# A change to a kernel

A Trainium2 kernel in Tile. Each change is traced through the code before it is run; then its result is given, and at the end why.

## The inputs

From the reference program:

~~~python
D_MODEL = 2048
BATCH = 1
SEQ = 512
DEPTH = 1
D_SSM = D_MODEL // 2
SSM_GROUP = 16
N_SSM_GROUPS = D_SSM // SSM_GROUP
SSM_STATE = 64
D_ATT = D_MODEL - D_SSM
N_HEADS = 16
N_KV_HEADS = 4
HEAD_DIM = D_ATT // N_HEADS
GQA = N_HEADS // N_KV_HEADS
KV_DIM = N_KV_HEADS * HEAD_DIM
ROT_DIM = HEAD_DIM // 4
ROPE_THETA = 500000.0
CMP_BLOCK = 32
CMP_STRIDE = 16
CMP_HIDDEN = 2 * HEAD_DIM
SEL_BLOCK = 64
N_SELECT = 16
WINDOW = 512
Q_BLOCK = 128
D_FF = 5632
CONV_WIDTH = 3
NORM_EPS = 1e-6
NEG_BIG = -1e30
DT_MIN = 1e-3
DT_MAX = 1e-1
IN_SPLITS = (D_SSM, D_ATT, KV_DIM, KV_DIM, KV_DIM, KV_DIM, KV_DIM, KV_DIM, 3 * N_HEADS)
D_IN = sum(IN_SPLITS)
kernel_name = 'hymba_s5_nsa_convffn_block'
_first_inputs = setup_inputs
_narrow_inputs = setup_inputs
~~~

The reference program's inputs, by name, type and shape:

~~~text
x: float32 [1, 512, 2048]
c: float32 [1, 2048]
w_ada: float32 [1, 2048, 12288]
b_ada: float32 [1, 12288]
g_mix_norm: float32 [1, 2048]
w_in: float32 [1, 2048, 3632]
lam_re: float32 [1, 64, 64]
lam_im: float32 [1, 64, 64]
log_dt: float32 [1, 64]
b_re: float32 [1, 64, 64, 16]
b_im: float32 [1, 64, 64, 16]
c_re: float32 [1, 64, 16, 64]
c_im: float32 [1, 64, 16, 64]
d_skip: float32 [1, 64, 16]
w_glu: float32 [1, 1024, 1024]
b_glu: float32 [1, 1024]
pe_k: float32 [1, 32, 64]
w1_k: float32 [1, 2048, 128]
w2_k: float32 [1, 128, 64]
pe_v: float32 [1, 32, 64]
w1_v: float32 [1, 2048, 128]
w2_v: float32 [1, 128, 64]
g_ssm_out: float32 [1, 1024]
g_nsa_out: float32 [1, 1024]
w_out: float32 [1, 2048, 2048]
g_ffn_norm: float32 [1, 2048]
w_up: float32 [1, 2048, 11264]
conv_w: float32 [1, 3, 11264]
conv_b: float32 [1, 11264]
w_down: float32 [1, 5632, 2048]
g_final: float32 [2048]
~~~

## The kernel

This version passes the check below. Parts that the changes do not touch are left out, as marked.

~~~python
import math
from contextlib import ExitStack
import numpy as np
import concourse.bass as bass
import concourse.tile as tile
from concourse import mybir
from concourse._compat import with_exitstack
F32 = mybir.dt.float32
F32R = mybir.dt.float32r
I32 = mybir.dt.int32
AF = mybir.ActivationFunctionType
ALU = mybir.AluOpType
PSUM = bass.MemoryType.PSUM
DRAM = bass.MemoryType.DRAM
P = 128
D = 2048
S = 512
KT = D // P
D_HALF = 1024
D_FF = 5632
NFF = D_FF // P
HD = 64
NCMP = 31
ROT = 16
EPS = 1e-6
BIG = 1e30
MAGIC = 12582912.0
LN2_HI = 0.693145751953125
LN2_LO = 1.42860682030941723212e-6
PI2_A = 6.28125
PI2_B = float(np.float32(np.round((2 * math.pi - PI2_A) * 2**19) / 2**19))
PI2_C = 2 * math.pi - PI2_A - PI2_B
V_BADA, V_GMIX, V_GFFN, V_GFIN, V_GSSM, V_GNSA, V_BGLU = 0, 96, 112, 128, 144, 152, 160
NV = 168
C_ID, C_T31, C_INVD, C_INVH, C_INVH4, C_SGN, C_NSGN, C_GRP, C_CHN, C_COS, C_SIN = (
    0, 192, 193, 194, 195, 196, 197, 198, 206, 334, 846)
NC_ = 1358
ADA = [2, 2, 3, 3, 2, 2, 3, 3, 2, 2, 2, 3, 2, 2, 2, 3]
CVB = 3
M_K, M_C = 0, 512
NM = 640
class Held:
    def __init__(self, engine, hold):
        self.engine, self.hold = engine, hold
    def __getattr__(self, name):
        def issue(*args, **kw):
            i = getattr(self.engine, name)(*args, **kw)
            self.hold(i)
            return i
        return issue
class Block:
    def __init__(self, ctx, tc, a):
        self.ctx, self.tc, self.a = ctx, tc, a
        self.nc = tc.nc
        self.V, self.A, self.T = tc.nc.vector, tc.nc.scalar, tc.nc.tensor
    def split(self, src, hi, lo, scale=None):
        if scale is None:
            return self.A.copy(hi, src), self.V.tensor_sub(lo, src, hi.bitcast(F32))
        else:
            self.A.activation(hi, src, AF.Copy, scale=scale)
            self.V.scalar_tensor_tensor(lo, src, scale, hi.bitcast(F32), op0=ALU.mult, op1=ALU.subtract)
    def weights(self, src, out=None, first=None):
        res = []
        with self.tc.high_priority():
            raw = self.wp.tile([P, 2048], F32, name="wr", bufs=2)
            self.nc.sync.dma_start(raw, src)
            for h in range(2):
                if out is None:
                    hi = self.wp.tile([P, 8, P], F32R, name="wh", bufs=2)
                    lo = self.wp.tile([P, 8, P], F32R, name="wl", bufs=2)
# ... lines 71 to 77 left out
    def mm3(self, ps, w, x, start, stop):
        (wh, wl), (xh, xl) = w, x
        self.T.matmul(ps, wh, xh, start=start, stop=False)
        self.T.matmul(ps, wh, xl, start=False, stop=False)
        self.T.matmul(ps, wl, xh, start=False, stop=stop)
    def ada(self, sec, kt, out, pool=None, bufs=None, late=False):
        if pool is None:
            t = self.wp.tile([P, 2048], F32, name="wr", bufs=2)
        else:
            t = pool.tile([P, 2048], F32, name="adw", bufs=bufs)
        if out.shape[-1] == 2:
# ... lines 89 to 94 left out
            return load
        load = (self.nc.gpsimd if sec == 4 and not late and kt > 1 else self.nc.sync).dma_start(t, self.a["wada"][sec, kt])
        if late:
            self.after([load], self.heads)
# ... lines 99 to 101 left out
    def after(self, insts, first):
        for i in insts:
            self.tc.add_manual_dep(i.ins, first.ins.name, mybir.DependencyInfo(
                mybir.DependencyClass.NoSync, mybir.DependencyReason.DATA), reason="order")
    def vec(self, i, n=1):
        return self.vecs[:, i:i + n]
    def cst(self, i, n=1):
        return self.cons[:, i:i + n]
    def rms(self, acc, inv_col, ps_pool, tag, bufs, n=4):
        p1 = ps_pool.tile([P, 4, P], F32, name=tag, bufs=bufs).rearrange("p a b -> p (a b)")
        for j in range(n):
            self.T.matmul(p1[:, j:j + 1], acc[:, P * j:P * j + P], self.cst(inv_col), start=True, stop=True)
        v = self.cp.tile([P, 4], F32, name="rms_v", bufs=2)
        self.rms_eps = self.V.tensor_scalar(v[:, 0:n], p1[:, 0:n], EPS, None, op0=ALU.add)
        r = self.cp.tile([P, 4], F32, name="rms_r", bufs=2)
        self.rms_pow = self.nc.gpsimd.tensor_tensor(r[:, 0:n], v[:, 0:n], self.mhalf.to_broadcast([P, n]), op=ALU.pow)
        p2 = ps_pool.tile([P, 4, P], F32, name=tag, bufs=bufs).rearrange("p a b -> p (a b)")
# ... lines 119 to 122 left out
    def setup(self):
        nc, tc, a, ctx = self.nc, self.tc, self.a, self.ctx
        self.cp = ctx.enter_context(tc.tile_pool(name="cp", bufs=1))
        self.wp = ctx.enter_context(tc.tile_pool(name="wp", bufs=1))
        self.dp = ctx.enter_context(tc.tile_pool(name="dp", bufs=1, space=DRAM))
        cp = self.cp
        self.vecs = cp.tile([P, 176], F32, name="vecs")[:, 0:NV]
        self.cons = cp.tile([P, 336], F32, name="cons")
        self.ident = self.cons[:, C_ID:C_ID + P]
        self.mhalf = cp.tile([P, 16], F32, name="mhalf")[:, 0:1]
        nc.vector.memset(self.mhalf, -0.5)
        self.mod = cp.tile([P, 6, KT], F32, name="mod")
        self.mad = cp.tile([P, 6, KT], F32, name="mad")
        d = self.dp
        self.u_d = d.tile([8, 8, P, 64], F32, name="u_d")
        self.z_d = d.tile([8, P, 8, 64], F32, name="z_d")
        self.k_s = d.tile([8, 16, 15 * P], F32, name="k_s")
        self.qk_d = d.tile([3, HD * 8, 2, S], F32, name="qk_d")
        self.c_d = d.tile([2, 2 * P, S], F32, name="c_d")
        self.sh_d = d.tile([1, D], F32, name="sh_d")
        self.x_d = d.tile([P, KT, S], F32, name="x_d")
        self.x2_d = d.tile([P, KT, S], F32, name="x2_d")
        self.a_d = d.tile([P, NFF, S], F32, name="a_d")
        self.v_d = d.tile([4, P, S], F32, name="v_d")
    def late(self, pool):
        nc = self.nc
        self.gates = pool.tile([P, 4, 48], F32, name="gates")
        self.kch = pool.tile([P, 4, 32], F32R, name="kch")
        self.kcl = pool.tile([P, 4, 32], F32R, name="kcl")
        self.vc = pool.tile([64, 4, 2, HD], F32R, name="vc")
        for t in (self.kch, self.kcl, self.vc):
            nc.gpsimd.memset(t.bitcast(F32), 0.0)
    def slices(self, src, kt):
        raw = self.wp.tile([P, 2080], F32, name="wr", bufs=2)[:, 0:1024].rearrange("p (k m) -> p k m", m=P)
        wh = self.wp.tile([P, 8, P], F32R, name="wh", bufs=2)
        wl = self.wp.tile([P, 8, P], F32R, name="wl", bufs=2)
        n = 8 if kt else 2
        for k in range(0, 8, n):
            x = slice(k, k + n)
            self.nc.sync.dma_start(raw[:, x], src[kt].rearrange("p (k m) -> p k m", m=P)[:, x])
            self.split(raw[:, x], wh[:, x], wl[:, x])
        return wh, wl
    def phase_a(self, hh, hl, tab, ps):
        nc, tc, a, V, A, T = self.nc, self.tc, self.a, self.V, self.A, self.T
        m, b = self.mod, self.mad
        with ExitStack() as st:
            pa = st.enter_context(tc.tile_pool(name="pa", bufs=1))
            pw = st.enter_context(tc.tile_pool(name="pw", bufs=1, side="right"))
            xq = [pa.tile([P, 4, S], F32, name=f"x{q}") for q in range(4)]
            xt = [xq[k // 4][:, k % 4] for k in range(KT)]
            rb = pa.tile([P, S], F32, name="rb")
# ... lines 174 to 183 left out
            acc = pa.tile([P, S], F32, name="acc")
            us = []
            with tc.tile_pool(name="s5p", bufs=1) as pp:
                pu = [ps.tile([P, S], F32, name="b", bufs=8) for _ in range(8)]
                for kt in range(KT):
                    asc = pa.tile([P, 2], F32, name="asc", bufs=4)
# ... lines 190 to 205 left out
                    if kt % 4 == 1:
                        sq = pw.tile([P, 2048], F32, name="adw", bufs=3).rearrange("p (a s) -> p a s", a=4)
# ... lines 208 to 214 left out
                    for i in range(8):
                        self.mm3(pu[i], (wh[:, i], wl[:, i]), (hh[kt], hl[kt]), kt == 0, kt == KT - 1)
                        if kt == KT - 1:
                            with tc.high_priority():
                                us.append(tab.tile([P, 8, 64], F32, name=f"hl{8 + i}"))
# ... lines 220 to 224 left out
            pk = [ps.tile([P, S], F32, name="b", bufs=8) for _ in range(8)]
            for kt in range(KT):
                ash = pa.tile([P, 1], F32, name="ash", bufs=4)
# ... lines 228 to 230 left out
                if kt >= 8:
                    hl[kt] = tab.tile([P, S], F32R, name=f"hl{kt}")
# ... lines 233 to 235 left out
                if kt == 4:
                    self.rot = tab.tile([P, 2, S], F32, name="rot")
                    nc.sync.dma_start(self.rot.rearrange("p a s -> p (a s)"), a["cons"][:, C_COS:])
                if kt == 1:
                    zero = pa.tile([P, 112], F32, name="zero")
# ... lines 241 to 252 left out
            def tmp(n):
                return pw.tile([P, 2048], F32, name="adw", bufs=3)[:, 0:S * n].rearrange("p (a s) -> p a s", s=S)
            for i in range(4):
                p = pk[i]
                if i == 0:
                    q, t = (pa.tile([P, 8, 64], F32, name="modt", bufs=2).rearrange("p a b -> p (a b)")
# ... lines 259 to 267 left out
    def modulate(self, x, gain, shift, rb, hi, lo, pool, t=None):
        if t is None:
            t = pool.tile([P, 8, 64], F32, name="modt", bufs=2).rearrange("p a b -> p (a b)")
        self.V.scalar_tensor_tensor(t, x, gain, rb, op0=ALU.mult, op1=ALU.mult)
        self.A.activation(hi, t, AF.Identity, bias=shift)
        return self.V.scalar_tensor_tensor(lo, t, shift, hi.bitcast(F32), op0=ALU.add, op1=ALU.subtract)
    def ada_rest(self, sec, kt, pool=None, bufs=2, late=False):
        acc = self.cp.tile([P, 1], F32, name="adac", bufs=4)
        self.ada(sec, kt, acc, pool, bufs, late)
        self.ada_out(sec, kt, acc)
    def ada_load(self, sec, kt, pool, bufs):
        t = pool.tile([P, 2048], F32, name="adw", bufs=bufs)
        self.nc.gpsimd.dma_start(t, self.a["wada"][sec, kt])
        return sec, kt, t
    def ada_row(self, sec, kt, t):
        acc = self.cp.tile([P, 1], F32, name="adac", bufs=4)
        self.V.scalar_tensor_tensor(t, t, 1.0, self.silc, op0=ALU.mult, op1=ALU.mult, accum_out=acc)
        self.ada_out(sec, kt, acc)
    def ada_out(self, sec, kt, acc):
        o = self.mod[:, sec, kt:kt + 1]
        if sec == 4:
            self.V.scalar_tensor_tensor(o, acc, self.vec(V_GFFN + kt), self.mad[:, sec, kt:kt + 1],
                                        op0=ALU.mult, op1=ALU.add)
        else:
            self.V.tensor_add(o, acc, self.mad[:, sec, kt:kt + 1])
    def s5_prep(self, pool, W):
        nc, tc, V = self.nc, self.tc, self.nc.gpsimd
        sgn, nsgn = self.cst(C_SGN), self.cst(C_NSGN)
        vin = W.tile([P, 3, 64], F32, name="vin")
        nc.gpsimd.dma_start(vin, self.a["s5v"])
        with tc.high_priority(-100000):
            n = [0]
            def t(shape=(P, 64), dt=F32, name=None):
                n[0] += 1
                return W.tile(list(shape), dt, name=name or f"sp{n[0]}")
            def stt(out, x, c, y, op0, op1):
                w = t(name="stt")
                V.tensor_scalar(w, x, c, None, op0=op0)
                V.tensor_tensor(out, w, y, op=op1)
# ... lines 307 to 342 left out
            def dbl(s, v):
                w, s2, v2 = t(name="dw"), t(), t()
                V.tensor_scalar(w, v, -1.0, 1.0, op0=ALU.mult, op1=ALU.add)
                stt(s2, s, 2.0, w, op0=ALU.mult, op1=ALU.mult)
                stt(v2, s, 2.0, s, op0=ALU.mult, op1=ALU.mult)
                return s2, v2
# ... lines 349 to 352 left out
            PR = pool.tile([P, 9, 64], F32, name="s5PR")
            PI = pool.tile([P, 9, 64], F32, name="s5PI")
# ... lines 355 to 358 left out
            def cmul(oR, oI, aR, aI, bR, bI, tm):
                V.tensor_mul(oR, aR, bR)
                V.tensor_mul(tm, aI, bI)
                V.tensor_sub(oR, oR, tm)
                V.tensor_mul(oI, aR, bI)
                V.tensor_mul(tm, aI, bR)
                V.tensor_add(oI, oI, tm)
            def bc(ap, m):
                return ap.unsqueeze(1).to_broadcast([P, m, 64])
            def square(m):
                cmul(PR[:, 8 - 2 * m:8 - m], PI[:, 8 - 2 * m:8 - m], PR[:, 8 - m:8], PI[:, 8 - m:8],
                     bc(PR[:, 8 - m], m), bc(PI[:, 8 - m], m), tmp[:, :m])
            square(1)
        yield
        V = Held(V, lambda i: self.after([i], self.rms_pow))
        with tc.high_priority(-100000):
# ... lines 375 to 383 left out
            fr = pool.tile([P, 64], F32, name="s5fr")
            fi = pool.tile([P, 64], F32, name="s5fi")
# ... lines 386 to 394 left out
            r8 = pool.tile([P, 64], F32, name="s5r8")
# ... lines 396 to 399 left out
            CB = pool.tile([P, 8, 64], F32, name="s5CB")
            SB = pool.tile([P, 8, 64], F32, name="s5SB")
            CA, SA = t((P, 8, 64)), t((P, 8, 64))
            CH = pool.tile([P, 4, 64], F32, name="s5CH")
            SH = pool.tile([P, 4, 64], F32, name="s5SH")
            c8 = t()
            V.tensor_scalar(c8, v8, -1.0, 1.0, op0=ALU.mult, op1=ALU.add)
            def powers(C, Sn, c, s):
                V.memset(C[:, 0], 1.0)
                V.memset(Sn[:, 0], 0.0)
                V.tensor_copy(C[:, 1], c)
                V.tensor_copy(Sn[:, 1], s)
                cmul(C[:, 2], Sn[:, 2], C[:, 1], Sn[:, 1], C[:, 1], Sn[:, 1], tmp[:, 0])
                cmul(C[:, 3], Sn[:, 3], C[:, 2], Sn[:, 2], C[:, 1], Sn[:, 1], tmp[:, 0])
                ec, es = t(), t()
                cmul(ec, es, C[:, 2], Sn[:, 2], C[:, 2], Sn[:, 2], tmp[:, 0])
                cmul(C[:, 4:8], Sn[:, 4:8], C[:, 0:4], Sn[:, 0:4], bc(ec, 4), bc(es, 4), tmp[:, :4])
                return ec, es
# ... lines 418 to 435 left out
    def s5_loads(self, o, W):
        nc, a = self.nc, self.a
        bc = W.tile([P, 2, 2, 8, 16], F32, name="s5bc", bufs=2)
        nc.sync.dma_start(bc, a["s5bc"][:, o])
        U = W.tile([P, 8, 64], F32, name="s5U", bufs=2)
        nc.sync.dma_start(U, self.u_d[o].rearrange("l (i g) j -> (l i) g j", g=8))
        return U, bc
    def s5_octet(self, o, Tb, W, ps):
        nc, V, A, T, a = self.nc, self.V, self.A, self.T, self.a
        g0 = 8 * o
        G = slice(g0, g0 + 8)
        hp = self.tc.high_priority
        U, bc = self.s5_next
        SS = W.tile([P, 8, 66], F32, name="s5SS")
        V.memset(SS[:, :, 0:1], 0.0)
        bx, cx = bc[:, 0], bc[:, 1]
        def b16(x):
            return x.unsqueeze(2).to_broadcast([P, 8, 16])
        bb = W.tile([P, 2, 8, 16], F32, name="s5bb")
        tb = W.tile([P, 2, 8, 16], F32, name="s5tb")
# ... lines 456 to 463 left out
        def kbc(tab, n):
            return tab[:, 9 - n:, G].rearrange("p k g -> p g k").unsqueeze(3).to_broadcast([P, 8, n, 16])
        def gbc(x, n):
            return x.unsqueeze(2).to_broadcast([P, 8, n, 16])
        w1 = W.tile([P, 8, 9, 16], F32, name="s5bg", bufs=3)[:, :, :8]
        tm = W.tile([P, 8, 9, 16], F32, name="s5bg", bufs=3)
# ... lines 470 to 472 left out
        TT = W.tile([P, 8, 9, 16], F32, name="s5TT", bufs=2)
        tm2 = W.tile([P, 8, 9, 16], F32, name="s5bg", bufs=3)
# ... lines 475 to 477 left out
        C = W.tile([P, 8, 8, 8], F32, name="s5C", bufs=2)
        Sn = W.tile([P, 8, 8, 8], F32, name="s5S", bufs=2)
        def ab(tab):
            return tab[:, :, G].rearrange("p a g -> p g a").unsqueeze(3).to_broadcast([P, 8, 4, 8])
        def ba(tab):
            return tab[:, :, G].rearrange("p b g -> p g b").unsqueeze(2).to_broadcast([P, 8, 4, 8])
        Ch, Sh = C[:, :, 0:4], Sn[:, :, 0:4]
        tc1 = W.tile([P, 8, 8, 8], F32, name="s5x", bufs=4)[:, :, 0:4]
# ... lines 486 to 488 left out
        tc2 = W.tile([P, 8, 8, 8], F32, name="s5x", bufs=4)[:, :, 0:4]
# ... lines 490 to 498 left out
        d0 = W.tile([P, 8, 64], F32, name="s5x", bufs=4)
        A.copy(d0, Tb["r8"][:, G].unsqueeze(2).to_broadcast([P, 8, 64]))
        V.memset(d0[:, :, 0:1], 0.0)
        W1 = W.tile([P, 8, P], F32, name="s5W1")
        with hp():
            for q in range(2):
                p = ps.tile([P, 4, P], F32, name="tp", bufs=2)
# ... lines 506 to 508 left out
        Kt = W.tile([P, 8, 9 * 16], F32, name="s5bg", bufs=3).rearrange("p a b -> p (a b)")
        Kt = Kt[:16, 0:1024].rearrange("p (g x) -> p g x", g=8)
        with hp():
            for q in range(2):
                p = ps.tile([P, 4, P], F32, name="tp", bufs=2)
# ... lines 514 to 517 left out
        dd = W.tile([16, 16, 8], F32, name="s5dd")
# ... lines 519 to 521 left out
        w3 = W.tile([P, 8, P], F32, name="s5w3")
        src = self.k_s[o]
        nc.gpsimd.dma_start(w3, bass.AP(src.tensor, src.offset, [[16, 8], [15 * P, 16], [15 * 16, 8], [1, P]]))
        bu = W.tile([P, 2], F32, name="bu", bufs=2)
        for h in range(2):
            wt = W.tile([P, 1024], F32, name="s5wt")
# ... lines 528 to 530 left out
        bg = W.tile([P, 8], F32, name="bg", bufs=2)
        V.tensor_add(bu[:, 0:1], bu[:, 0:1], bu[:, 1:2])
        V.tensor_scalar(bg, self.cst(C_GRP, 8), bu[:, 0:1], None, op0=ALU.mult)
        ub = W.tile([P, 8], F32, name="ub", bufs=2)
        with hp():
            p = ps.tile([P, S], F32, name="acc", bufs=4)
# ... lines 537 to 540 left out
        with hp():
            E = ps.tile([P, S], F32, name="acc", bufs=4)
            for g in range(8):
                T.matmul(E[:, 64 * g:64 * g + 64], W1[:, g], U[:, g], start=True, stop=True)
            E2 = W.tile([P, S], F32, name="s5x", bufs=4)
            A.copy(E2[0:64], E[64:P])
            A.copy(E2[64:P], E[0:64])
        z0 = W.tile([P, S], F32, name="s5x", bufs=4)
        z1 = W.tile([P, S], F32, name="s5x", bufs=4)
        z2 = W.tile([P, S], F32, name="s5x", bufs=4)
# ... lines 551 to 554 left out
        with hp():
            z3 = ps.tile([P, S], F32, name="acc", bufs=4)
            T.matmul(z3, self.cst(C_ID + 64, P), z2, start=True, stop=True)
        z4 = W.tile([P, S], F32, name="s5x", bufs=4)
        z5 = W.tile([P, S], F32, name="s5x", bufs=4)
# ... lines 560 to 562 left out
        with hp():
            Y = ps.tile([P, S], F32, name="acc", bufs=4)
# ... lines 565 to 568 left out
            zz = W.tile([P, 8, 64], F32, name="s5x", bufs=4)
            A.activation(zz.rearrange("p g j -> p (g j)"), Y, AF.Gelu_apprx_tanh)
            nc.gpsimd.dma_start(self.z_d[o].rearrange("(h g) l j -> l h g j", g=8), zz)
    def proj(self, i, hh, hl, ps):
        w = self.weights(self.a["wp"][i])
        p = ps.tile([P, S], F32, name="mm", bufs=2)
        for k in range(KT):
            wh, wl = w[k // 8]
            self.mm3(p, (wh[:, k % 8], wl[:, k % 8]), (hh[k], hl[k]), k == 0, k == KT - 1)
        return p
    def rope(self, p, q, t, co, si, half):
        V = self.V
        for o in range(0, P, 2 * half):
            V.tensor_mul(t[o:o + half], p[o + half:o + 2 * half], si[o + half:o + 2 * half])
            V.tensor_mul(t[o + half:o + 2 * half], p[o:o + half], si[o:o + half])
        V.tensor_mul(q, p, co)
        V.tensor_add(q, q, t)
        return q
    def spill(self, dst, q, t, scale=None):
        self.split(q, t[:, 0], t[:, 1], scale)
        self.nc.gpsimd.dma_start(dst, t.bitcast(F32))
    def phase_b1(self, hh, hl):
        nc, tc, a, V, A, T = self.nc, self.tc, self.a, self.V, self.A, self.T
        with ExitStack() as st:
            W = st.enter_context(tc.tile_pool(name="pb", bufs=1, reuse_waits="tile"))
            ps = st.enter_context(tc.tile_pool(name="psb", bufs=1, reuse_waits="tile", space=PSUM))
            SW = st.enter_context(tc.tile_pool(name="ps5", bufs=1, reuse_waits="tile"))
            self.s5_next = self.s5_loads(0, SW)
            rt = W.tile([P, 2, S], F32R, name="sp", bufs=1).bitcast(F32)
            nc.sync.dma_start(rt, a["rt"])
            nc.sync.dma_start(self.sh_d.rearrange("o (p k) -> (o p) k", k=KT), self.mod[:, 0])
            shb = self.shb = W.tile([P, D], F32, name="shb")
            self.after([nc.gpsimd.dma_start(shb, self.sh_d.to_broadcast([P, D]))], self.v_spill)
            n = 0
            def octet(n):
                if n:
                    self.s5_next = self.s5_loads(n, SW)
                self.s5_octet(n, self.Tb, SW, ps)
            for i in range(12):
# ... lines 608 to 610 left out
                with tc.high_priority():
                    if i < 4:
                        q = W.tile([P, S], F32, name="qr", bufs=2)
                        if i == 0:
                            t = W.tile([P, S], F32, name="qt")
# ... lines 616 to 624 left out
                    else:
                        g, t = divmod(i, 4)
                        if t == 0:
                            q = W.tile([P, S], F32, name="qr", bufs=2)
                            p = self.rope(p, q, W.tile([P, S], F32, name="qt"), self.rot[:, 0], self.rot[:, 1], 64)
                        t2 = W.tile([P, 2, S], F32R, name="sp", bufs=1)
# ... lines 631 to 638 left out
    def gate(self, hh, hl, W, ps):
        nc, a, V, A, T = self.nc, self.a, self.V, self.A, self.T
        wg = self.wp.tile([P, 2048], F32, name="wr", bufs=2)
        nc.sync.dma_start(wg[:, 0:1024], a["wgl"])
        gw = [self.wp.tile([P, 8, 2, 64], F32R, name="wh", bufs=2) for _ in range(2)]
# ... lines 644 to 646 left out
        p = ps.tile([P, S], F32, name="mm", bufs=2)
# ... lines 648 to 654 left out
        gs = W.tile([P, S], F32, name="qr", bufs=2)
# ... lines 656 to 658 left out
    def gate_tail(self, gs, ps):
        V, A, T = self.V, self.A, self.T
        pt = ps.tile([P, 4, 48], F32, name="tp", bufs=2)
        for t in range(4):
            T.transpose(pt[:, t], gs[:48, P * t:P * t + P], self.ident[:48, :48])
        A.activation(self.gates, pt, AF.Tanh, scale=0.5)
        V.tensor_scalar(self.gates, self.gates, 0.5, 0.5, op0=ALU.mult, op1=ALU.add)
        g0 = self.gates[:, 0].rearrange("p (h c) -> p h c", c=3)[:, :, 0]
        V.tensor_scalar(g0, g0, self.cst(C_T31), None, op0=ALU.mult)
    def compress(self, kind, W, ps):
        nc, a, V, A, T = self.nc, self.a, self.V, self.A, self.T
        w1 = []
        for i in range(2):
            w = self.wp.tile([P, 8, P], F32R, name="wl" if i else "wh", bufs=2).bitcast(F32)
            nc.sync.dma_start(w, a["w1"][kind, :, 8 * i:8 * i + 8])
            w1 += [w[:, m] for m in range(8)]
        raw = self.wp.tile([P, 2080], F32, name="wr", bufs=2)
# ... lines 676 to 680 left out
        pb = ps.tile([P, 4, P], F32, name="tp", bufs=2).rearrange("p a b -> p (a b)")
# ... lines 682 to 687 left out
        bias = W.tile([P, 1], F32, name="cbias", bufs=2)
        V.tensor_copy(bias, pb[:, 3, 32:33])
        t = W.tile([P, S], F32, name="qt")
# ... lines 691 to 694 left out
        po = ps.tile([P, 4, P], F32, name="tp", bufs=2).rearrange("p a b -> p (a b)")
# ... lines 696 to 707 left out
    def load_heads(self, h, W):
        nc = self.nc
        Q = W.tile([P, 4, S], F32R, name="Q", bufs=1)
        K = [W.tile([P, 2, 32 * (1 - b) + S], F32R, name=f"K{b}", bufs=1) for b in range(2)]
        for i, x in enumerate((self.kch, self.kcl)):
            nc.vector.tensor_copy(K[0][:, i, 0:32], x[:, h].bitcast(F32))
        Vt = self.pg.tile([P, S], F32, name="z", bufs=3).rearrange("p (t d) -> p t d", d=P)
# ... lines 715 to 722 left out
        Vs = W.tile([P, 4, 2, 2, HD], F32R, name="Vs", bufs=2)
# ... lines 724 to 726 left out
    def attention(self, yatt, first, W, ps, fillers):
# ... lines 728 to 733 left out
        for i, (h, qt) in enumerate(steps):
            if qt == 0 and h:
                kvt[h] = self.load_heads(h, W)
            cur = self.scores(h, qt, *kvt[h], W, ps)
            if prev is not None:
                self.values(*prev, yatt, W, ps)
            prev = (h, qt, kvt[h][2], *cur)
            while nf < len(fillers) - 1 and nf * sum(cost) < sum(cost[:i + 1]) * (len(fillers) - 1):
                fillers[nf]()
                nf += 1
            for j in range(sum(ADA[:i]), sum(ADA[:i + 1])):
                self.ada_rest(2 + j // 16, j % 16, late=True)
        self.values(*prev, yatt, W, ps)
        fillers[-1]()
    def scores(self, h, qt, Q, K, Vs, W, ps):
# ... lines 749 to 752 left out
        mins = W.tile([P, 12], F32, name="mins", bufs=2)
        sums = W.tile([P, 12], F32, name="sums", bufs=2)
        rs = W.tile([P, 12], F32, name="rs", bufs=2)
        Pt = [[None] * 2 for _ in range(4)]
        Pc = W.tile([P, 4, 32], F32, name="Pc", bufs=2)
        q = [Q[:, hd, P * qt:P * qt + P] for hd in range(4)]
        smc = W.tile([P, 4, 32], F32, name="smc", bufs=2)
        def softmax(hd, c, o, x, m, p):
            c += 3 * hd
            V.tensor_tensor_reduce(o, x, m, 1.0, 3e38, ALU.add, ALU.min, mins[:, c:c + 1])
            A.activation(p, o, AF.Exp, bias=mins[:, c:c + 1], scale=-1.0, accum_out=sums[:, c:c + 1])
        nc_ = 32 if qt < 3 else 0
        if not nc_:
            sc = ps.tile([P, S], F32, name="s", bufs=2)
# ... lines 767 to 772 left out
        for hd in range(4):
            for b in range(2):
                s = ps.tile([P, S], F32, name="s", bufs=2)
# ... lines 776 to 781 left out
                sm = W.tile([P, S], F32, name="sm", bufs=2)
                Pt[hd][b] = W.tile([P, S], F32, name="Pt", bufs=12)
# ... lines 784 to 792 left out
    def values(self, h, qt, Vs, Pt, Pc, yatt, W, ps):
        V, A, T = self.V, self.A, self.T
        pv = ps.tile([P, 2, 2, P], F32, name="pv", bufs=1)
        pvf = pv.rearrange("p a b q -> p (a b q)")
        tp = ps.tile([P, 4, P], F32, name="tp", bufs=3)
        for hd in range(4):
            T.transpose(tp[:32, hd], Pc[:, hd], self.ident)
        th = W.tile([64, 4, P], F32R, name="tch", bufs=1)
# ... lines 801 to 804 left out
        for kt in range(qt + 1):
            for b in range(2):
                tp = ps.tile([P, 4, P], F32, name="tp", bufs=3)
                for hd in range(4):
                    T.transpose(tp[:, hd], Pt[hd][b][:, P * kt:P * kt + P], self.ident)
                th = W.tile([P, 4, P], F32R, name="th", bufs=2)
                tl = W.tile([P, 4, P], F32R, name="tl", bufs=2)
                self.split(tp, th, tl)
                T.matmul(pvf[0:64], Vs[:, kt, b, 0], tl.rearrange("p a q -> p (a q)"), start=False, stop=False)
                T.matmul(pvf, Vs[:, kt, b].rearrange("p a d -> p (a d)"), th.rearrange("p a q -> p (a q)"),
                         start=False, stop=kt == qt and b == 1)
        sl = slice(P * qt, P * qt + P)
        lo = W.tile([P, 8, 64], F32, name="modt", bufs=2).rearrange("p a b -> p (a b)")
        lo = lo[0:64].rearrange("p (a b q) -> p a b q", a=2, b=2)
        A.copy(lo, pv[64:P])
        for i in range(2):
            V.tensor_add(yatt[64 * i:64 * i + 64, 2 * h:2 * h + 2, sl], pv[0:64, :, i], lo[:, :, i])
        if qt == 3 or h == 3 and qt == 1:
            sl = slice(P * (qt - 1) if h == 3 else 0, P * (qt + 1))
            for k in (2 * h, 2 * h + 1):
# ... lines 825 to 827 left out
    def glu(self, m, zh, zl, ps, W):
        V, A = self.V, self.A
# ... lines 830 to 832 left out
        p = ps.tile([P, S], F32, name="mm", bufs=2)
        for k in range(8):
            self.mm3(p, (wh[:, k], wl[:, k]), (zh[:, k], zl[:, k]), k == 0, k == 7)
        t = W.tile([P, S], F32, name="gt", bufs=1)
        A.activation(t, p, AF.Tanh, bias=self.bgl[:, m:m + 1], scale=0.5)
        z = self.pg.tile([P, S], F32, name="z", bufs=3)
# ... lines 839 to 843 left out
    def z_in(self, o):
        return self.z_d[o]
    def add_square(self, acc, y, first, W, tag="cv", bufs=CVB):
        if first:
            self.A.activation(acc, y, AF.Square)
        else:
            sq = W.tile([P, S], F32, name=tag, bufs=bufs)[:, 0:y.shape[-1]]
            self.A.activation(sq, y, AF.Square)
            self.V.tensor_add(acc, acc, sq)
    def group_norm(self, acc, y, n, inv_col, gv, hi, lo, ps, W):
        V, A = self.V, self.A
        rb = W.tile([P, S], F32, name="grb", bufs=1)
        A.copy(rb, self.rms(acc, inv_col, ps, "mm", 2))
        for k in range(n):
            t = W.tile([P, 8, 64], F32, name="modt", bufs=2).rearrange("p a b -> p (a b)")
            V.scalar_tensor_tensor(t, y[:, k], gv[:, k:k + 1], rb, op0=ALU.mult, op1=ALU.mult)
            self.split(t, hi[:, k], lo[:, k])
    def phase_b2(self, yatt, yh, yl, ps):
        nc, tc, a, V, A = self.nc, self.tc, self.a, self.V, self.A
        with ExitStack() as st:
            W = st.enter_context(tc.tile_pool(name="pd", bufs=1, reuse_waits="tile"))
            with tc.high_priority():
                self.msk = W.tile([P, NM], F32, name="msk")
                nc.sync.dma_start(self.msk, a["msk"])
                first = self.load_heads(0, W)
            W.tile([P, S], F32, name="sm", bufs=2)
            W.tile([P, S], F32, name="gt", bufs=1)
            W.tile([P, 8, 64], F32, name="modt", bufs=2)
            self.yssm = W.tile([P, 8, S], F32, name="yssm")
            self.bgl = W.tile([P, 8], F32, name="bgl")
            V.tensor_scalar(self.bgl, self.vec(V_BGLU, 8), 0.5, None, op0=ALU.mult)
            gsh = W.tile([P, 8], F32, name="gsh")
            V.tensor_scalar(gsh, self.vec(V_GSSM, 8), 0.5, None, op0=ALU.mult)
            for k in range(8):
                z = self.pg.tile([P, S], F32, name="z", bufs=3)
                nc.sync.dma_start(z.rearrange("p (l j) -> p l j", l=8), self.z_in(k))
                self.split(z, yh[:, k], yl[:, k])
            def wout(u):
                if u == 0:
                    self.group_norm(self.acc_ssm, self.yssm, 8, C_INVH4, gsh, yh, yl, ps, W)
                for e, p in enumerate(self.wout_pair(u, 0, yh, yl, ps)):
                    mt = 2 * u + e
                    x = self.pg.tile([P, S], F32, name="z", bufs=3)
                    nc.sync.dma_start(x, a["xT"][:, mt])
                    V.scalar_tensor_tensor(x, p, self.mod[:, 2, mt:mt + 1], x, op0=ALU.mult, op1=ALU.add)
                    nc.gpsimd.dma_start(self.x_d[:, mt], x)
# ... lines 890 to 892 left out
    def wout_pair(self, u, half, yh, yl, ps):
        w = self.weights(self.a["wout"][u // 2, half, u % 2])
        for wh, wl in w:
            p = ps.tile([P, S], F32, name="mm", bufs=2)
            for k in range(8):
                self.mm3(p, (wh[:, k], wl[:, k]), (yh[:, k], yl[:, k]), k == 0, k == 7)
            yield p
    def norm2(self, f, ps, W):
        sl = slice(256 * f, 256 * f + 256)
        self.A.copy(self.rb2[:, sl], self.rms(self.acc2[:, sl], C_INVD, ps, "tp", 3, 2))
    def phase_c(self, x2, yatt, yh, yl, W, Wa, ps):
        nc, tc, a, V, A, T = self.nc, self.tc, self.a, self.V, self.A, self.T
        Wa.tile([P, 2048], F32, name="adw", bufs=4)
        W.tile([P, S], F32, name="cv", bufs=CVB)
        W.tile([P, 8, P], F32R, name="rh", bufs=2)
        W.tile([P, 8, P], F32R, name="rl", bufs=2)
        na = sum(ADA) - 32
        rows = []
        def row():
            nonlocal na
            if na < KT:
                rows.append(self.ada_load(4, na, Wa, 4))
                na += 1
            if rows and (na == KT or len(rows) > 3):
                self.ada_row(*rows.pop(0))
        row()
        row()
        for q in range(4):
            nc.sync.dma_start(x2[q], self.x_d[:, 4 * q:4 * q + 4])
        def add(mt, p, sl):
            x = x2[mt // 4][:, mt % 4, sl]
            V.scalar_tensor_tensor(x, p, self.mod[:, 2, mt:mt + 1], x, op0=ALU.mult, op1=ALU.add)
            self.add_square(self.acc2[:, sl], x, mt == 0, W)
            nc.gpsimd.dma_start(self.x2_d[:, mt, sl], x)
        def first():
            w = self.weights(a["wout"][0, 1, 0])
            p = [ps.tile([P, S], F32, name="mm", bufs=2) for _ in range(2)]
            for f in range(2):
                sl = slice(256 * f, 256 * f + 256)
                for k in range(8):
                    y = yatt[:, k, sl]
                    V.scalar_tensor_tensor(y, y, self.vec(V_GNSA + k), self.rba[f], op0=ALU.mult, op1=ALU.mult)
                    self.split(y, yh[:, k, sl], yl[:, k, sl])
                    for e, (wh, wl) in enumerate(w):
                        self.mm3(p[e][:, sl], (wh[:, k], wl[:, k]), (yh[:, k, sl], yl[:, k, sl]), k == 0, k == 7)
            return p
        for u in range(7):
            for e, p in enumerate(self.wout_pair(u, 1, yh, yl, ps) if u else first()):
                add(2 * u + e, p, slice(0, S))
                row()
        nc.sync.dma_start(self.taps, a["taps"])
        V.tensor_scalar(self.tapn, self.taps[:, NFF:, 0:3], -1.0, None, op0=ALU.mult)
        w = self.weights(a["wout"][3, 1, 1])
        for f in range(2):
            sl = slice(256 * f, 256 * f + 256)
            for e, (wh, wl) in enumerate(w):
                p = ps.tile([P, 4, P], F32, name="tp", bufs=3).rearrange("p a b -> p (a b)")[:, sl]
                for k in range(8):
                    self.mm3(p, (wh[:, k], wl[:, k]), (yh[:, k, sl], yl[:, k, sl]), k == 0, k == 7)
                add(14 + e, p, sl)
                if f:
                    self.norm2(e, ps, W)
                    if e == 0:
                        self.eps0 = self.rms_eps
    def conv(self, p, c, W, neg=False):
        o = W.tile([P, S], F32, name="cv", bufs=CVB)
        t = self.tapn[:, c - NFF] if neg else self.taps[:, c]
        w = [t[:, j:j + 1] for j in range(3)] + [self.taps[:, c, 3:4]]
        self.A.activation(o, p, AF.Identity, bias=w[3], scale=w[2])
        self.V.scalar_tensor_tensor(o[:, 1:], p[:, :S - 1], w[1], o[:, 1:], op0=ALU.mult, op1=ALU.add)
        self.V.scalar_tensor_tensor(o[:, 2:], p[:, :S - 2], w[0], o[:, 2:], op0=ALU.mult, op1=ALU.add)
        return o
    def gated(self, m, val, gate, neg, W):
        val, gate = self.conv(val, m, W), self.conv(gate, NFF + m, W, neg)
        self.A.activation(gate, gate, AF.Silu)
        self.V.tensor_mul(val, val, gate)
        self.nc.gpsimd.dma_start(self.a_d[:, m], val)
    def phase_d(self, x2, W, st):
        tc = self.tc
        st2 = self.ctx
        with ExitStack() as sd:
            R = self.inp = st2.enter_context(tc.tile_pool(name="pr", bufs=1, reuse_waits="tile", side="right"))
            op = self.operands = {n: [R.tile([P, 8, 256], F32R, name=f"{n}{x}") for x in "hl"]
                                  for n in ("b11", "b21", "t4", "t1")}
            R = sd.enter_context(tc.tile_pool(name="pt", bufs=1, reuse_waits="tile", side="right"))
            ps = sd.enter_context(tc.tile_pool(name="psf", bufs=1, reuse_waits="tile", space=PSUM))
            for n in ("t2", "b22", "t3"):
                op[n] = [R.tile([P, 8, 256], F32R, name=f"{n}{x}") for x in "hl"]
# ... lines 981 to 984 left out
    def up_first(self, x2, W, R, ps):
        nc, tc, a, V, A = self.nc, self.tc, self.a, self.V, self.A
        op = self.operands
        def sets(c, first):
            w = [[None, None], [None, None]]
            with tc.high_priority():
                raw = []
                for e in range(2):
                    raw.append(self.wp.tile([P, 2048], F32, name="wr", bufs=2))
                    nc.sync.dma_start(raw[e], a["wup"][NFF * e + c])
                for kh in range(2):
                    for e in range(2):
                        if kh:
                            wh, wl = (self.wp.tile([P, 8, P], F32R, name=n, bufs=2) for n in ("wh", "wl"))
                        else:
                            wh, wl = (W.tile([P, 8, P], F32R, name=n, bufs=2) for n in ("rh", "rl"))
                        parts = self.split(raw[e][:, 1024 * kh:1024 * kh + 1024].rearrange("p (k m) -> p k m", m=P), wh, wl)
                        if c:
                            self.after(parts, first)
                        elif kh or e:
                            self.after(parts[1:], first)
                        w[kh][e] = wh, wl
            return w
        quarter = {(0, 0): op["b11"], (1, 0): op["b21"], (1, 1): op["b22"], (0, 1): op["t3"]}
        for c in range(2):
            w = sets(c, self.modulated if c else self.eps0)
            p = ps.tile([P, 4, 256], F32, name="sa", bufs=2)
# ... lines 1012 to 1035 left out
        op["t3"] = [R.tile([P, 8, 256], F32R, name=f"t3{x}") for x in "hl"]
        for j in range(2):
            self.split(x2[j][:, :, 256:], *(t[:, 4 * j:4 * j + 4] for t in op["t3"]))
    def load_inputs(self, n):
        r = self.inp.tile([P, 8, 256], F32R, name=f"b11{'hl'[n % 2]}").bitcast(F32).rearrange("p a s -> p (a s)")
        self.nc.sync.dma_start(r, self.a_d[:, 4 * n:4 * n + 4].rearrange("p a s -> p (a s)"))
        return r
    def split_inputs(self, n, r):
        hi, lo = (self.inp.tile([P, 8, 256], F32R, name=("b21", "t4", "t1")[n % 3] + x).rearrange("p a s -> p (a s)")
                  for x in "hl")
        for i in range(4):
            x = slice(S * i, S * i + S)
            self.split(r[:, x], hi[:, x], lo[:, x])
        return [(hi[:, S * i:S * i + S], lo[:, S * i:S * i + S]) for i in range(4)]
    def up_rest(self, ps):
        nc, tc, a, V, A = self.nc, self.tc, self.a, self.V, self.A
        op = self.operands
        with tc.tile_pool(name="pe", bufs=1, reuse_waits="tile") as W:
            turn = [0]
            def pair(src):
                turn[0] += 1
                if turn[0] % 2:
                    wh, wl = (self.wp.tile([P, 8, P], F32R, name=n, bufs=2) for n in ("wh", "wl"))
                else:
                    wh, wl = (W.tile([P, 8, P], F32R, name=n, bufs=2) for n in ("xh", "xl"))
                self.split(src.rearrange("p (k m) -> p k m", m=P), wh, wl)
                return wh, wl
            for n, d in (("e", 3), ("u", 2), ("n", 2)):
                W.tile([P, d, 256], F32, name=n, bufs=1 if n == "u" else 2)
            W.tile([P, 256], F32, name="p1", bufs=2)
            W.tile([P, S], F32, name="cv", bufs=CVB)
            for c in range(2, NFF):
                with tc.high_priority():
                    ra = self.wp.tile([P, 2048], F32, name="wr", bufs=2)
                    nc.sync.dma_start(ra, a["wup"][c])
                    rb = W.tile([P, 2048], F32, name="wq", bufs=2)
                    nc.sync.dma_start(rb, a["wup"][NFF + c])
                a11, a12, a21, a22 = (r[:, 1024 * i:1024 * i + 1024] for r in (ra, rb) for i in range(2))
                sa = ps.tile([P, 4, 256], F32, name="sa", bufs=2)
                sb = ps.tile([P, 4, 256], F32, name="sb", bufs=2)
                def product(out, src, x, add=None):
                    with tc.high_priority():
                        if add is not None:
                            V.tensor_add(src, src, add)
                        wh, wl = pair(src)
                    xh, xl = op[x]
                    for k in range(8):
                        self.mm3(out, (wh[:, k], wl[:, k]), (xh[:, k], xl[:, k]), k == 0, k == 7)
# ... lines 1084 to 1087 left out
                p1 = W.tile([P, 256], F32, name="p1", bufs=2)
# ... lines 1089 to 1099 left out
                e = W.tile([P, 3, 256], F32, name="e", bufs=2)
                u = W.tile([P, 2, 256], F32, name="u", bufs=1)
                g = W.tile([P, 2, 256], F32, name="n", bufs=2)
                def two(x):
                    return x.unsqueeze(1).to_broadcast([P, 2, 256])
# ... lines 1105 to 1109 left out
    def down(self):
        nc, tc, a, V, A = self.nc, self.tc, self.a, self.V, self.A
        with ExitStack() as st:
            ps = st.enter_context(tc.tile_pool(name="psg", bufs=1, reuse_waits="tile", space=PSUM))
            H = st.enter_context(tc.tile_pool(name="pf", bufs=1, reuse_waits="tile"))
            x2 = H.tile([P, KT, S], F32, name="x2")
            acc = H.tile([P, S], F32, name="acc2")
            def inputs(n):
                return self.split_inputs(n, self.load_inputs(n))
            def add(m, w, acts, sl, end=False, c=None, X=None):
                p = ps.tile([P, 4, P], F32, name="dn", bufs=6).rearrange("p a b -> p (a b)")[:, sl]
                n = len(acts)
                for k in range(n):
                    self.mm3(p, w(k), [x[:, sl] for x in acts[k]], k == 0, k == n - 1)
                x = x2[:, m, sl]
                gate = self.mod[:, 5, m:m + 1]
                if c == 0:
                    A.copy(x, p)
                elif c in (1, 2):
                    V.tensor_add(x, x, p)
                else:
                    if c == 3:
                        r = X.tile([P, S], F32, name="xr", bufs=4)
                        nc.sync.dma_start(r, self.x2_d[:, m])
                        V.scalar_tensor_tensor(x, x, gate, r, op0=ALU.mult, op1=ALU.add)
                    V.scalar_tensor_tensor(x, p, gate, x, op0=ALU.mult, op1=ALU.add)
                if end:
                    self.add_square(acc[:, sl], x, m == 0, H)
                    A.mul(x, x, self.vec(V_GFIN + m))
            whole = slice(0, S)
            L = ExitStack()
            X = L.enter_context(tc.tile_pool(name="pl", bufs=1, reuse_waits="tile"))
            self.silc = X.tile([P, D], F32, name="silc")
            nc.sync.dma_start(self.silc, a["cB"])
            A.activation(self.silc, self.silc, AF.Silu)
            na = 0
            for c in range(5):
                acts = inputs(2 * c) + inputs(2 * c + 1) if c else self.acts
                if c == 3:
                    L.close()
                    X = L.enter_context(tc.tile_pool(name="px", bufs=1, reuse_waits="tile"))
                for q in range(8):
                    w = self.weights(a["wdn"][c, q])
                    for e in range(2):
                        if 3 * na < 16 * c + 2 * q + e and na < KT:
                            self.ada_rest(5, na, X, 2)
                            na += 1
                        wh, wl = w[e]
                        add(2 * q + e, lambda k: (wh[:, k], wl[:, k]), acts, whole, c=c, X=X)
            L.close()
            acts = inputs(10)
            E = st.enter_context(tc.tile_pool(name="po", bufs=1, reuse_waits="tile"))
            def quad(w, e):
                wh, wl = w[e // 2]
                return lambda k: (wh[:, 4 * (e % 2) + k], wl[:, 4 * (e % 2) + k])
# ... lines 1165 to 1169 left out
            w.append(self.weights(a["wdl"][3], E.tile([P, 4, 8, P], F32R, name="wz")))
            out = E.tile([P, KT, S], F32, name="out")
            rb = [None, None]
            def norm(f):
                so = slice(256 * f, 256 * f + 256)
                rb[f] = H.tile([P, S], F32, name="cv", bufs=CVB)[:, 0:256]
                A.copy(rb[f], self.rms(acc[:, so], C_INVD, ps, "up", 2, 2))
            def final(f):
                so = slice(256 * f, 256 * f + 256)
                k0 = 0
                for n in ((2,) * 8 if not f else (2, 2, 4, 4, 2, 2)):
                    k = slice(k0, k0 + n)
                    V.tensor_mul(out[:, k, so], x2[:, k, so], rb[f].unsqueeze(1).to_broadcast([P, n, 256]))
                    nc.sync.dma_start(a["out"][:, k, so], out[:, k, so])
                    k0 += n
            for f in range(2):
                for e in range(8):
                    if f and e == 2:
                        norm(0)
                    add(8 + e, quad(w[e // 4], e % 4), acts, slice(256 * f, 256 * f + 256), True)
# ... lines 1190 to 1192 left out
    def run(self):
        tc = self.tc
        self.setup()
        self.ctx.enter_context(tc.tile_pool(name="rp", bufs=1, side="right")).tile([P, 24], F32, name="pad")
        sc = ExitStack()
        self.silc = sc.enter_context(tc.tile_pool(name="sc", bufs=1, side="right")).tile([P, D], F32, name="silc")
        lt = ExitStack()
        with tc.tile_pool(name="ph", bufs=1) as ph:
            hh, hl = map(list, zip(*[[ph.tile([P, S], F32R, name=f"h{x}{k}") for x in "hl"] for k in range(KT)]))
            with tc.tile_pool(name="psa", bufs=1, space=PSUM) as ps:
                self.phase_a(hh, hl, ph, ps)
            self.late(lt.enter_context(tc.tile_pool(name="pk", bufs=1, reuse_waits="tile", side="right")))
            self.phase_b1(hh, hl)
        ta = self.ctx.enter_context(tc.tile_pool(name="ta", bufs=1, reuse_waits="tile"))
        self.taps = ta.tile([P, 88, 4], F32, name="taps")
        self.tapn = ta.tile([P, 160], F32, name="tapn")[:, 0:3 * NFF].rearrange("p (c j) -> p c j", j=3)
        with ExitStack() as st:
            with ExitStack() as sg:
                pg = self.pg = sg.enter_context(tc.tile_pool(name="pg", bufs=1, reuse_waits="tile", side="right"))
                ps = sg.enter_context(tc.tile_pool(name="psd", bufs=1, reuse_waits="tile", space=PSUM))
                self.acc_att = pg.tile([P, S], F32, name="acc_att")
                self.acc_ssm = pg.tile([P, S], F32, name="acc_ssm")
                self.rba = [pg.tile([P, 256], F32, name=f"rba{i}") for i in range(2)]
                yatt = pg.tile([P, 8, S], F32, name="yatt")
                yh = pg.tile([P, 8, S], F32R, name="yh")
                yl = pg.tile([P, 8, S], F32R, name="yl")
                self.phase_b2(yatt, yh, yl, ps)
                px = st.enter_context(tc.tile_pool(name="px", bufs=1, reuse_waits="tile"))
                x2 = [px.tile([P, 4, S], F32, name=f"x2{q}") for q in range(4)]
                self.acc2 = px.tile([P, S], F32, name="acc2")
                self.rb2 = px.tile([P, S], F32, name="rb2")
                W = st.enter_context(tc.tile_pool(name="py", bufs=1, reuse_waits="tile"))
                with tc.tile_pool(name="pz", bufs=1, reuse_waits="tile") as Wa:
# ... lines 1226 to 1230 left out
def kernel_body(ctx: ExitStack, tc: tile.TileContext, aps: dict):
    Block(ctx, tc, aps).run()
# ... lines 1233 to 1265 left out
    def oct(x, axis=0):
        x = np.moveaxis(x, axis, 0)
        x = x.reshape(8, 8, 16, -1).transpose(0, 2, 1, 3).reshape(x.shape)
        return np.moveaxis(x, 0, axis)
    def vt(v):
        return v.reshape(-1, P).T
    def tiles(w, kt, mt):
        return cc(w.reshape(kt, P, mt, P).transpose(2, 1, 0, 3).reshape(mt, P, kt * P))
# ... lines 1274 to 1290 left out
    def heads(x, i):
        return x[:, :, 16 * i:16 * i + 16].transpose(0, 2, 1).reshape(D, P)
# ... lines 1293 to 1308 left out
    def two(x):
        return np.concatenate([x, x], 0)
    o["s5v"] = cc(np.stack([two(g["lam_re"][0].T), two(g["lam_im"][0].T),
                            np.broadcast_to(g["log_dt"][0][None, :], (P, 64))], 1))
    def ri(re, im):
        x = np.stack([np.concatenate([re, im]), np.concatenate([im, re])], 1)
        return cc(x.reshape(P, 2, 8, 8, 16).transpose(0, 2, 1, 3, 4))
# ... lines 1316 to 1329 left out
def kernel(**inputs):
# ... lines 1331 to 1334 left out
    for name, arr in _layout(inputs).items():
        arrays[f"in_{name}_dram"] = arr
        aps[name] = nc.dram_tensor(f"in_{name}_dram", arr.shape, mybir.dt.from_np(arr.dtype),
                                   kind="ExternalInput").ap()
    aps["out"] = nc.dram_tensor("out_0_dram", (P, KT, S), F32, kind="ExternalOutput").ap()
# ... lines 1340 to 1345 left out
~~~

## The check

Each version is built for the chip and then run in the instruction-level simulator with its race detector on. The run must end, and the outputs must be finite and agree with the reference within bounds. A version can fail by a data race, a semaphore race, a deadlock, NaN or inf, wrong values, a read of memory that it has not written, or a refusal by the build. The simulator fills memory that was never written with NaN and refuses most reads of bytes that still belong to an earlier tile. Tile gives a tile its slot at its first write; tiles of one tag take their slots in the order in which the code first writes them, while other ready work may be reordered; a deadlock over slots is found when the kernel is built. The race detector takes semaphore waits and drains, with what follows from them, as order. Queue order serves between TensorE's matmuls and transposes, except in the row-tile case below; on another engine it does not order a compute instruction's write after an earlier compute instruction's read, whatever the distance. It also counts as data races, when nothing orders them, two engines on one PSUM bank and 32-partition quadrant, reads included; two matmuls from different row tiles of one tiling mode into one bank and quadrant; and two Pool instructions in which different Q7 cores both read or both write the same 16 partitions, the cores being counted from each operand's start partition. A wait on an engine's compute instruction covers its earlier compute instructions. Most reads of SBUF or PSUM bytes last written under another tensor's name are refused, padding included.

## Change 1, to the kernel above

~~~diff
--- before.py
+++ after.py
@@ -35,7 +35,7 @@
 C_ID, C_T31, C_INVD, C_INVH, C_INVH4, C_SGN, C_NSGN, C_GRP, C_CHN, C_COS, C_SIN = (
     0, 192, 193, 194, 195, 196, 197, 198, 206, 334, 846)
 NC_ = 1358
-ADA = [2, 2, 3, 3, 2, 2, 3, 3, 2, 2, 2, 3, 2, 2, 2, 3]
+ADA = [2, 2, 2, 2, 2, 2, 2, 2, 2, 2, 2, 2, 2, 2, 2, 2]
 CVB = 3
 M_K, M_C = 0, 512
 NM = 640
@@ -913,10 +913,8 @@
             if na < KT:
                 rows.append(self.ada_load(4, na, Wa, 4))
                 na += 1
-            if rows and (na == KT or len(rows) > 3):
-                self.ada_row(*rows.pop(0))
-        row()
-        row()
+        for i in range(4):
+            row()
         for q in range(4):
             nc.sync.dma_start(x2[q], self.x_d[:, 4 * q:4 * q + 4])
         def add(mt, p, sl):
@@ -939,6 +937,9 @@
         for u in range(7):
             for e, p in enumerate(self.wout_pair(u, 1, yh, yl, ps) if u else first()):
                 add(2 * u + e, p, slice(0, S))
+                self.ada_row(*rows.pop(0))
+                if u == 6:
+                    self.ada_row(*rows.pop(0))
                 row()
         nc.sync.dma_start(self.taps, a["taps"])
         V.tensor_scalar(self.tapn, self.taps[:, NFF:, 0:3], -1.0, None, op0=ALU.mult)
~~~

### Trace

1. The hunks, in order.
 - `ADA` becomes sixteen 2s. It sets how many `ada_rest(2 + j // 16, j % 16, late=True)` calls each attention step makes (tags `wr` and `adac`, tile `mod`), and it sets `na` in `phase_c`.
 - `row()` loses its pop branch, and the two opening calls become four (tag `adw`, 4 slots in `Wa`).
 - The `u` loop gains `self.ada_row(*rows.pop(0))` after each `add`, and a second one when `u == 6`.

2. `ADA` sums. The old list runs 2, 4, 7, 10, 12, 14, 17, 20, 22, 24, 26, 29, 31, 33, 35, 38, so `na` started at 6. The new sum is 32, so `na = sum(ADA) - 32 = 0`. Attention now covers j = 0..31, which is sections 2 and 3 with kt 0..15 each. Section 4 with kt 0..5 leaves attention and must come from `phase_c`.

3. Does `phase_c` cover all sixteen section-4 rows, and does a pop ever meet an empty list? The opening calls load kt 0, 1, 2, 3, giving length 4.
 - Trip 1 (u=0, e=0): pop kt 0, load kt 4, length 4.
 - Trip 7 (u=3, e=0): pop kt 6, load kt 10, length 4.
 - Trip 12 (u=5, e=1): pop kt 11, load kt 15, `na` = 16, length 4.
 - Trip 13 (u=6, e=0): pop kt 12 and 13, no load, length 2.
 - Trip 14: pop kt 14 and 15, length 0.

 Sixteen loads meet sixteen pops, with no IndexError and no row left over.

4. Slots of `adw`. `Wa.tile([P, 2048], F32, name="adw", bufs=4)` and `ada_load(4, na, Wa, 4)` agree on shape and count. Four live tiles fill four slots. The fifth load (kt 4) takes the slot of kt 0, whose only readers and writer are the load and the in-place `scalar_tensor_tensor(t, t, 1.0, self.silc, ..., accum_out=acc)` of `ada_row`. That instruction now comes before `row()` in the code, so the release precedes the request. Could it form a cycle? The load of kt 4 waits for VectorE's row 0, which waits for the load of kt 0, an earlier Pool DMA that waits for nothing later. The chain ends there. The footprint stays 4 × 8 KiB.

5. The Pool queue also carries `dma_start(self.x2_d[:, mt, sl], x)`. On trip 1 that store waits on the VectorE update of x and the load of kt 4 follows. The update needs PSUM from `wout_pair` or `first()` and x2 from the sync queue, neither of which waits on an `adw` load. No loop forms.

6. `adac` has 4 slots in `cp`. In trips 13 and 14 two are taken per trip. Each is written by `accum_out` and read by the next VectorE op in `ada_out`, so it is free soon after. The Trainium skill's VectorE page warns that a following op can read a just-written [P,1] result stale without a semaphore. Here both accesses name the same Tile tile `acc`, so the tracked read-after-write gets its wait.

7. Later readers of section 2. `wout(u)` reads `self.mod[:, 2, mt:mt + 1]` with mt = 2u, 2u+1 as a filler in attention, and fillers are issued before the step's `ada_rest` calls. Section 2 now finishes after step 7 instead of step 6. Could a filler precede its gate? Before step i's rows, kt 0..2i-1 are written, so u ≤ i-1 is needed. `wout(0)` normalises `self.yssm` with `acc_ssm`, so eight `glu` outputs must come first. If each m is its own filler, `wout(u)` has index at least 8 + u and needs 8 + u < 15 × the cost fraction with sixteen fillers. At i = 8 with a fraction near 9/16 that gives u = 0 against an allowed 7; at i = 15, u reaches at most 6 against 14. The cost, step and filler lists are left out, so the exact indices are unseen, yet the margin is several pairs.

8. Section 3 ends at j = 31, step 15. The modulation that consumes sections 3 and 4 belongs to `phase_d` and `up_first`, partly left out. Section 4 ends in trip 14, inside `phase_c`. `ada_out` uses the same formula for `sec == 4` whichever path supplies acc: `acc * V_GFFN + mad`. The values for kt 0..5 change only in how acc is reduced, a rounding difference at most. The lines of `ada` that reduce are left out.

9. `self.silc` and `self.mad[:, 4, kt]` are read for kt 0..5 at a later point. Previously `silc` was read in `phase_c` up to kt 15, in the u loop, so the `sc` tile is alive there. All sixteen `mad` columns had readers before. Nothing read is new under its name.

10. The `wr` ring: six late loads vanish, which may shift which of two slots some later `weights` raw tiles take. Each is still written by its own DMA before its splits, and Tile tracks the reuse. VectorE work added near `eps0` lies earlier in the code than `rms_eps`, and the manual edges go from later splits to it, so none points backwards.

11. Weighing: no fault found. The riskiest new access is the load of kt 4 into kt 0's slot, closed by `self.ada_row(*rows.pop(0))` standing before `row()`. The remaining doubt is the filler order in hidden lines. The forecast is a pass.

Verdict before the run: it passes the check (chance of passing: 91 in 100).

### Result

The version passed the check. It also gave the right result on a Trainium2 chip.

## Why change 1 passed

A near version read memory that it had not written, or went out of bounds:

~~~text
RuntimeError: Attempt to read data for sbuf tensor mod_67 (id: 9) accessed memory that's uninitialized
~~~

From that version to this one:

~~~diff
--- before.py
+++ after.py
@@ -914,8 +914,6 @@
                 rows.append(self.ada_load(4, na, Wa, 4))
                 na += 1
-            if rows and (na == KT or len(rows) > 3):
-                self.ada_row(*rows.pop(0))
-        row()
-        row()
+        for i in range(4):
+            row()
         for q in range(4):
             nc.sync.dma_start(x2[q], self.x_d[:, 4 * q:4 * q + 4])
@@ -940,4 +938,7 @@
             for e, p in enumerate(self.wout_pair(u, 1, yh, yl, ps) if u else first()):
                 add(2 * u + e, p, slice(0, S))
+                self.ada_row(*rows.pop(0))
+                if u == 6:
+                    self.ada_row(*rows.pop(0))
                 row()
         nc.sync.dma_start(self.taps, a["taps"])
~~~

`phase_c` must finish the section-4 rows. With every `ADA` entry 2, `na = sum(ADA) - 32` is 0 instead of 6, so attention makes no section-4 row and all sixteen fall to `phase_c`. The easiest break is a row loaded but never reduced, which leaves its column of `self.mod[:, 4]` unwritten.

Here four opening `row()` calls load kt 0 to 3. Each of the 14 trips pops one row before `row()`, and `if u == 6:` pops one more in each of the last two trips. That is 14 + 2 = 16 pops for 16 loads, and at most four tiles are live in the four `adw` slots.

The near version kept the old rule: two opening calls and 14 in the loop, with a pop only if `na == KT or len(rows) > 3`. Its calls 1 to 3 pop nothing. Calls 4 to 16 pop one each, 13 in all, so kt 13, 14 and 15 stay in `rows`. Their `ada_out` never runs, and the message reports an uninitialized read in `mod_67`, likely those columns at the modulation. With `na` = 6 the same rule was enough: the ten loads end at call 10, and `na == KT` lets calls 11 to 13 drain the last three.

The deciding rule, that a column be written before it is read, comes from the code and the message.

The trace in hindsight. The forecast was right. Step 3 decided it: it ran the queue by hand and matched sixteen loads with sixteen pops, ending at length 0, which is exactly what the near version fails to do. 

Step 7 rested on left-out `cost`, `steps` and filler lists, with sixteen fillers and a uniform cost as guesses. Step 8 rested on the hidden reduction in `ada`. The pass, in the simulator and on the chip, settles for this build that no `wout` filler reads a gate too early and that the values stay within bounds. The last step named slot reuse as the riskiest access, while the near version failed on the drain of `rows`.

To carry over. When a change moves work from one stage into a software queue in another, count loads and pops to the last trip with the new starting index, and check that the queue ends empty and never pops while empty.
